# A change to a kernel

A Trainium2 kernel in Tile. Each change is traced through the code before it is run; then its result is given, and at the end why.

## The inputs

From the reference program:

~~~python
D_MODEL = 1024
BATCH = 1
SEQ = 1024
DEPTH = 1
PLE_DIM = 256
HEAD_DIM = 64
FOX_HEADS = 8
SB_HEADS = 8
FOX_WIDTH = FOX_HEADS * HEAD_DIM
SB_WIDTH = SB_HEADS * HEAD_DIM
D_FF = 2816
Q_BLOCK = 128
EPS = 1e-6
FORGET_BIAS_INIT = 2.0
IN_SIZES = (FOX_WIDTH, FOX_WIDTH, FOX_WIDTH, FOX_HEADS, SB_WIDTH, SB_WIDTH, SB_WIDTH, D_MODEL, D_MODEL)
IN_WIDTH = 3 * FOX_WIDTH + FOX_HEADS + 3 * SB_WIDTH + 2 * D_MODEL
kernel_name = "hybrid_fox_stickbreak_macaron_ple"
_drawn_inputs = setup_inputs
def setup_inputs(seed: int = 0) -> dict:
    key = jax.random.key(seed)
    ks = jax.random.split(key, 24)
    def w(k, shape, fan_in):
        return jax.random.normal(k, shape, jnp.float32) * (fan_in ** -0.5)
    def gain(k, shape):
        return 1.0 + 0.05 * jax.random.normal(k, shape, jnp.float32)
    L = DEPTH
    return {
        "x": jax.random.normal(ks[0], (BATCH, SEQ, D_MODEL), jnp.float32),
        "p": jax.random.normal(ks[1], (DEPTH, BATCH, SEQ, PLE_DIM), jnp.float32),
        "ffn1_norm": gain(ks[2], (L, D_MODEL)),
        "ffn1_w_gate": w(ks[3], (L, D_MODEL, D_FF), D_MODEL),
        "ffn1_w_up": w(ks[4], (L, D_MODEL, D_FF), D_MODEL),
        "ffn1_w_down": w(ks[5], (L, D_FF, D_MODEL), D_FF),
        "mix_norm": gain(ks[6], (L, D_MODEL)),
        "w_in": w(ks[7], (L, D_MODEL, IN_WIDTH), D_MODEL),
        "forget_bias": FORGET_BIAS_INIT + 0.1 * jax.random.normal(ks[8], (L, FOX_HEADS), jnp.float32),
        "q_norm": gain(ks[9], (L, HEAD_DIM)),
        "k_norm": gain(ks[10], (L, HEAD_DIM)),
        "w_branch_fox": w(ks[11], (L, FOX_WIDTH, D_MODEL), FOX_WIDTH),
        "w_branch_sb": w(ks[12], (L, SB_WIDTH, D_MODEL), SB_WIDTH),
        "w_out": w(ks[13], (L, D_MODEL, D_MODEL), D_MODEL),
        "ffn2_norm": gain(ks[14], (L, D_MODEL)),
        "ffn2_w_gate": w(ks[15], (L, D_MODEL, D_FF), D_MODEL),
        "ffn2_w_up": w(ks[16], (L, D_MODEL, D_FF), D_MODEL),
        "ffn2_w_down": w(ks[17], (L, D_FF, D_MODEL), D_FF),
        "ple_norm": gain(ks[18], (L, D_MODEL)),
        "w_ple_gate": w(ks[19], (L, D_MODEL, D_MODEL), D_MODEL),
        "w_ple_proj": w(ks[20], (L, PLE_DIM, D_MODEL), PLE_DIM),
    }
def setup_inputs(seed=0):
    import zlib
    import numpy as np
    out = dict(_drawn_inputs(seed))
    spreads = {}
    factors = {'ffn1_norm': 2.688,
     'forget_bias': 33.536,
     'q_norm': 7.221,
     'k_norm': 7.121,
     'ffn2_norm': 3.37,
     'ple_norm': 56.208}
    for name, (base, spread) in spreads.items():
        noise = np.random.default_rng([zlib.crc32(name.encode()), seed]).standard_normal(out[name].shape)
        drawn = base * np.exp(spread * noise) if base else spread * noise
        out[name] = __import__('jax').numpy.asarray(drawn.astype(out[name].dtype))
    for name, factor in factors.items():
        out[name] = (out[name] * factor).astype(out[name].dtype)
    return out
~~~

## The kernel

This version passes the check below. Parts that the changes do not touch are left out, as marked.

~~~python
from contextlib import ExitStack
from itertools import chain as seq, islice
import types
import concourse.bass as bass
import concourse.tile as tile
from concourse import mybir
from concourse._compat import with_exitstack
from concourse.masks import make_identity
F32 = mybir.dt.float32
F32R = mybir.dt.float32r
BF16 = mybir.dt.bfloat16
AF = mybir.ActivationFunctionType
# ... lines 13 to 15 left out
P = 128
S = 1024
# ... lines 18 to 22 left out
HD = 64
# ... lines 24 to 26 left out
PSUM = {"sc": 3, "pt": 2, "av": 1, "pf": 2}
BUFS = {"X": 2, "H": 4, "RAW": 2, "WH": 3, "WL": 3, "T": 6, "GF": 2, "RN": 2,
        "Q": 2, "KH": 2, "KL": 2, "Y": 2, "PT": 4}
# ... lines 30 to 37 left out
):
    nc = tc.nc
    cp = ctx.enter_context(tc.tile_pool(name="const", bufs=1))
    st = ctx.enter_context(tc.tile_pool(name="stats", bufs=4))
    sb = ctx.enter_context(tc.tile_pool(name="sb", bufs=2))
    pp = ctx.enter_context(tc.tile_pool(name="pp", bufs=2, space=bass.MemoryType.PSUM))
    dp = ctx.enter_context(tc.tile_pool(name="dram", bufs=1, space=bass.MemoryType.DRAM))
    uid = [0]
    def nm(s):
        uid[0] += 1
        return f"{s}_{uid[0]}"
    def slot(tag, shape, dt=F32):
        pad = -shape[-1] % 16
        t = sb.tile([*shape[:-1], shape[-1] + pad], dt, tag=tag, bufs=BUFS[tag], name=nm(tag))
        return t[:, :, :shape[-1]] if pad else t
    def stat(shape, tag, bufs=4):
        return st.tile(shape, F32, tag=tag, bufs=bufs, name=nm(tag))
    ring = [0, 0, 0]
    def bank(tag):
        return pp.tile([P, 512], F32, tag=tag, bufs=PSUM[tag], name=nm("ps"))
    def ps1():
        ring[0] += 1
        return bank(("pt", "pf", "pt", "pf")[ring[0] % 4])
    def ps2():
        ring[1] += 1
        return bank(("sc", "sc", "sc", "av")[ring[1] % 4])
    last = {}
    manual = [False]
    def pe(ins):
        order("pe", ins)
    def order(key, ins):
        prev = last.get(key)
        if prev is not None and not manual[0]:
            tc.add_manual_dep(ins.ins, prev.ins.name, NOSYNC, reason="order")
        last[key] = ins
    def f(ap):
        return ap.bitcast(F32)
    def run(steps):
        for _ in steps:
            pass
    def weave(steps, side):
        done = 0
        for _ in steps:
            done += 1
            for call in side.pop(done, ()):
                call()
        assert not side
    def split(hi, lo, src, eng_hi, eng_lo, ordered=False):
        a = nc.scalar.copy(hi, src) if eng_hi is nc.scalar else eng_hi.tensor_copy(hi, src)
        b = eng_lo.tensor_sub(lo, src, f(hi))
        if ordered:
            order("act" if eng_hi is nc.scalar else "dve", a)
            order("dve", b)
# ... lines 91 to 100 left out
    def wsplit(raw, nk, n, tags=("WH", "WL"), eng_lo=nc.gpsimd):
        hi = whigh(raw, nk, n, tags[0])
        return hi, wlow(raw, hi, nk, n, tags[1], eng_lo)
    def whigh(raw, nk, n, tag):
        hi = slot(tag, [P, nk, n], F32R)
        order("wh", nc.scalar.copy(hi[:], raw[:]))
        return hi
    def wlow(raw, hi, nk, n, tag, eng_lo=nc.gpsimd):
        lo = slot(tag, [P, nk, n], F32R)
        if nk == 1:
            parts = [(slice(None), slice(None), slice(i * n // 2, (i + 1) * n // 2)) for i in range(2)]
        else:
            parts = [(slice(None), slice(i * nk // 2, (i + 1) * nk // 2)) for i in range(2)]
        for part in parts:
            ins = eng_lo.tensor_sub(lo[part], raw[part], f(hi[part]))
            if eng_lo is nc.gpsimd:
                order("wl", ins)
# ... lines 118 to 135 left out
    yd = dp.tile([8, 2, P, S], F32, name="y_pairs")
# ... lines 137 to 139 left out
    def scratch():
        return {"t": [slot("PT", [P, 2, 512]) for _ in range(2)], "n": 0}
    def norm_begin(X, i, half, q, tags=("Q", "Q", "KH", "KH")):
        return {"x": X, "g": gains[:, i, :], "half": half, "q": q, "tags": tags, "w": {}}
    def norm_sq(N, k, eng=nc.gpsimd):
# ... lines 145 to 153 left out
        add = lambda eng: eng.tensor_add(N["acc"], N["acc"], d)
        if eng is None:
            return lambda: add(nc.vector)
        add(eng)
    def norm_sum(N, ps):
        acc = N.pop("acc")
# ... lines 160 to 166 left out
    def norm_row(N, ps):
        rs = N.pop("r")
# ... lines 169 to 180 left out
    def norm_high(N, k):
        if "B" not in N:
            N["B"] = [slot("H", [P, 2, 4, 512], F32R) for _ in range(2)]
        nc.scalar.copy(N["B"][k // 4][:, 0, k % 4, :], N["x"][:, k, :])
# ... lines 185 to 189 left out
    def spread(gB):
        ones = slot("T", [1, P])
        nc.vector.memset(ones[:], 1.0)
        banks = [bank("sc") for _ in range(2)]
# ... lines 194 to 198 left out
    def busy(n):
        if not zero:
            zero.append(slot("T", [P, 512], BF16))
            nc.vector.memset(zero[0][:], 0.0)
            return
        ps = bank("av")
        for _ in range(n):
            pe(nc.tensor.matmul(ps[:], zero[0][:, 0:P], zero[0][:], start=True, stop=True))
    def rows_stat(N, t, tag, first=False):
# ... lines 208 to 214 left out
        else:
            nc.gpsimd.tensor_scalar(ss[:], ss[:], EPS, None, ALU.add)
        nc.gpsimd.tensor_tensor(rs[:], ss[:], mhalf[:, 0:1], ALU.pow)
    def rows_mul(N, t):
        nc.vector.scalar_tensor_tensor(N["h"][t][:], N["x"][:, t, :], N["r"].pop(t)[:], N["g"][:], ALU.mult, ALU.mult)
# ... lines 220 to 224 left out
    def rows_high(N, t, new_bank):
        cs = slice(t * P, (t + 1) * P)
        N["v"] = N.get("v", {})
        N["v"][t] = [turn(N["h"][t], b, new_bank()) for b in range(2)]
        for b in range(2):
            nc.scalar.copy(N["B"][b][:, 0, :, cs], N["v"][t][b])
    def rows_low(N, t):
        cs = slice(t * P, (t + 1) * P)
        for b, v in enumerate(N["v"].pop(t)):
            nc.vector.tensor_sub(N["B"][b][:, 1, :, cs], v, f(N["B"][b][:, 0, :, cs]))
# ... lines 235 to 272 left out
    def up_step(N, X, dst, F, i, t):
# ... lines 274 to 282 left out
        elif i == 5:
            if t == 0:
                norm_sum(N[0], bank("pt"))
            elif t == 2:
                norm_row(N[0], bank("pf"))
# ... lines 288 to 291 left out
        elif i == 6:
            finished(X, dst, 1, t)
            if t == 0:
                norm_mul(N[0], 7)
                N[0]["q"]["t"].append(slot("Y", [P, 2, 512]))
# ... lines 297 to 299 left out
            N[0]["adds"].append(norm_sq(N[1], t, None))
            for k in ((0, 1, 2), (3, 4), (5, 6), (7,))[t]:
                norm_low(N[0], k)
            if t == 3:
                for add in N[0].pop("adds"):
                    add()
    def up_first(N, F):
# ... lines 307 to 310 left out
        norm_sum(N[1], bank("sc"))
# ... lines 312 to 317 left out
        norm_row(N[1], bank("av"))
# ... lines 319 to 335 left out
    UP_TAGS = {"raw": {0: ("GF", "RN"), 1: ("WH", "WH"), 2: ("RAW", "RAW"), 3: ("WH", "WH"), 4: ("KH", "KL")}, "sum": {1: "WH", 2: "KL", 3: "KL"}, "hl": ("WL", "WL", "WL", "KL") + ("PT",) * 4 + ("WL", "WL", "WL", "PT"), "B": HOMES}
# ... lines 337 to 346 left out
    def make_down(wdown, hid, chunks, scale, sum_tags):
# ... lines 348 to 354 left out
        def wd_block(c, k, dh, tags):
            out = []
            for (j0, j1), tag in zip(pairs(c), tags):
                t = slot(tag, [P, 2, 512])[:, 0:j1 - j0, :]
                nc.sync.dma_start(t, wdown[k][:, j0:j1, dh * 512:dh * 512 + 512])
                out.append(t)
# ... lines 361 to 375 left out
        def load_hid(c, i, held=None):
            raw = A_[c, i] = []
            tags = (("GF", "RN"), ("KH", "KL"), ("Q", "Q"))[(7 * c + i) % 3]
            for (j0, j1), tag in zip(pairs(c), tags):
                if held is not None and j1 == chunks[c][1]:
# ... lines 381 to 383 left out
                raw.append(t)
            if held is not None:
                raw.append(held)
# ... lines 387 to 393 left out
        def prep(c, i):
            wt = D_[c, *((0, 0), (1, 0), ("t2",), ("t1",), (1, 1), (0, 1), (1, 0))[i]]
            for which, src in ((1, wt), (0, A_.pop((c, i), ()))):
# ... lines 397 to 406 left out
        def product(c, i, X):
            g = 0 if i in (0, 2, 5, 6) else 1
            fresh = i in (0, 1, 3)
            if fresh:
                groups[g] = [bank(t) for t in (("sc", "sc", "sc", "av"), ("pt", "pf", "pt", "pf"))[g]]
            act, wt = OP.pop((c, i))
# ... lines 413 to 420 left out
            def evict(t):
# ... lines 422 to 424 left out
                else:
                    nc.vector.scalar_tensor_tensor(xs, groups[g][t][:], scale, xs, ALU.mult, ALU.add)
# ... lines 427 to 439 left out
    def make_up(N, src, nm_, tags, first_fn, first_done=None, over=None):
# ... lines 441 to 447 left out
        def part(n, m):
            r = W[n]["r"]
            one, two = slice(0, P), slice(P, 256)
# ... lines 451 to 453 left out
        def plain(f_, half, parts=(0, 1), out=True):
            if parts[0] == 0:
                bank_of["plain", f_] = bank(("pt", "pf")[f_])
            ps = bank_of["plain", f_]
            i = 12 * parts[0]
            for kh in parts:
# ... lines 460 to 466 left out
        def silu(f_, half):
            if 0 not in E:
                E[0] = [slot(t, [P, 2, 512]) for t in ("GF", "RN")]
            nc.scalar.activation(E[0][f_][:, half, :], bank_of.pop(("plain", f_))[:], first_fn)
# ... lines 471 to 483 left out
        def prep(n, m, eng=nc.vector):
# ... lines 485 to 488 left out
            tag = tags["hl"][k] if k < len(tags["hl"]) else tags.get("cycle", ("WL", "WL", "WL", "Q", "Q", "PT"))[k % 6]
# ... lines 490 to 499 left out
        def product(n, m, cols=slice(0, 512)):
            key = (n, {1: "b", 6: "b", 7: "b", 4: "b", 2: "a", 5: "d", 3: "d"}[m])
            if m in (1, 2, 5):
                bank_of[key] = bank({"b": "sc", "a": "pt", "d": "pf"}[key[1]])
# ... lines 504 to 527 left out
        def pieces(m, a, j):
            t = B[m]
            if not isinstance(t, list):
                return [(slice(0, 4), cut(t, a, j))]
            if rows():
                return [(slice(2 * i, 2 * i + 2), t[2 * a + i][:, :, j * P:(j + 1) * P]) for i in range(2)]
            return [(slice(0, 1), t[2 * a + j // 2][:, j % 2:j % 2 + 1, :])]
        def high(m, j, src):
            for ks, hi in pieces(m, 0, j):
                nc.scalar.copy(hi, src[:, ks] if len(src.shape) == 3 and src.shape[1] > 1 else src)
        def low(m, j, src, eng=nc.vector):
            for (ks, hi), (_, lo) in zip(pieces(m, 0, j), pieces(m, 1, j)):
                eng.tensor_sub(lo, src[:, ks] if src.shape[1] > 1 else src, f(hi))
# ... lines 541 to 554 left out
        def combo_a(j):
# ... lines 556 to 559 left out
            if rows():
                C["w", j] = slot(tags["w"][j], [P, 2, 4, P])
                for i in range(2):
                    C["turn"] = C.get("turn", 0) + 1
                    nc.scalar.copy(w(j, i), turn(N[1]["h"][j], i, bank(("pf", "av", "pf", "sc", "pt", "av", "pt", "sc")[C["turn"] - 1])))
# ... lines 565 to 631 left out
    def ffn(N, wg, wu, wd, resid, hid, tags, entry, tail):
# ... lines 633 to 639 left out
        def evict(n, m, ps):
            up, j = n % 2, n // 2
            if m == 1:
                E[n] = [slot(t, [P, 2, 512]) for t in tags.get("E", {}).get(n, (("GF", "RN"), ("Y", "Y"))[up])]
            e1, e2 = E[n]
            if m == 1:
                nc.scalar.copy(e1[:, 0, :], ps[:])
            elif m == 6:
                nc.scalar.copy(e1[:, 1, :], ps[:])
            elif m == 7:
                nc.scalar.copy(e2[:, 1, :], ps[:])
# ... lines 651 to 676 left out
        down = make_down(wdown, hid, [(0, 4), (4, 7), (7, 11)], 0.5, ("Y", "PT"))
        manual[0] = True
        with tc.manual_schedule():
            U.evict = evict
            entry(U)
            for s, (n, m) in enumerate(seqn):
# ... lines 683 to 686 left out
                if n % 2 and m == (4 if n == 1 else 3) and n < nm_ - 1:
                    hidden_sums(n, ("PT", "PT"))
# ... lines 689 to 700 left out
            X = [slot("X", [P, KD, 512]) for _ in range(2)][::-1]
# ... lines 702 to 707 left out
            for s, (c, i) in enumerate(steps):
# ... lines 709 to 728 left out
                for t in range(4):
# ... lines 730 to 733 left out
                    if final:
                        tail.step(i, t)
# ... lines 736 to 763 left out
    def add_load(cell, fn):
        cell["i"] = len(loads)
        loads.append([cell, fn])
    def weights(cell, ahead=2):
        for i in range(cell["i"] + ahead):
# ... lines 769 to 771 left out
        return cell["w"]
    def fill_bank():
        return bank("pf")
    def wide_bank():
        ring[2] += 1
        return bank(("pf", "sc", "av", "sc", "pf", "sc")[ring[2] % 6])
    def v_units(col, extra, cell, new_bank=fill_bank):
        n = 256 + extra
        add_load(cell, lambda: mix_nat([(col, col + n)], NAT))
        def unit(t):
            weights(cell)
            if t == 0:
                cell["v"] = slot("X", [P, NT, 4, P], F32R)
            ps = new_bank()
            yield from nat_steps(ps, t, cell["w"], n, hT)
            v2 = cell["v"]
            src = ps[:, :256].rearrange("p (h d) -> p h d", h=4)
            split(v2[:, t, :, 0:HD], v2[:, t, :, HD:P], src, nc.scalar, nc.vector)
# ... lines 790 to 792 left out
    def fox_qk_units(pair, cell, tags=NAT, sq_tag="PT", new_bank=fill_bank):
        add_load(cell, lambda: mix_nat([(FQ + pair * P, FQ + pair * P + P), (FK + pair * P, FK + pair * P + P)], tags))
        def unit(t):
            weights(cell)
            if t == 0:
                cell["n"] = [slot("RN", [P, 4, 2, 2, HD]) for _ in range(2)]
                cell["ss"] = [stat([P, 4, 4], "qkss", 4) for _ in range(2)]
            half, q = divmod(t, 4)
            ps = new_bank()
            yield from nat_steps(ps, t, cell["w"], 256, hT)
            N = cell["n"][half]
# ... lines 804 to 806 left out
            nc.scalar.copy(N[:, q].rearrange("p h s d -> p s h d"), src)
            nc.vector.reduce_sum(cell["ss"][half][:, q, :], sq[:].rearrange("p (g d) -> p g d", g=4), axis=AX.X)
            if q == 3:
                ss = cell["ss"][half][:].rearrange("p a b -> p (a b)")
                nc.vector.tensor_scalar(ss, ss, 1.0 / HD, EPS, ALU.mult, ALU.add)
                nc.gpsimd.tensor_tensor(ss, ss, mhalf[:], ALU.pow)
                nv = N[:].rearrange("p a h s d -> p (a h s) d")
                nc.gpsimd.tensor_mul(nv, nv, ss.unsqueeze(2).broadcast_to([P, 16, HD]))
# ... lines 815 to 817 left out
    def fill_stacks(stacks, ps, cs, gain=None):
        Q, KH, KL = stacks
        a, b = slice(0, HD), slice(HD, P)
        if gain is None:
            nc.scalar.copy(KH[:, cs], ps[:])
            nc.vector.tensor_sub(KL[:, cs], ps[:], f(KH[:, cs]))
        else:
            nc.scalar.activation(KH[:, cs], ps[:], AF.Copy, scale=gain[:])
            nc.vector.scalar_tensor_tensor(KL[:, cs], ps[:], gain[:], f(KH[:, cs]), ALU.mult, ALU.subtract)
        for dst, src in ((Q[a, cs], KH[a, cs]), (Q[b, cs], KL[a, cs]), (KH[a, cs], KH[b, cs]), (KL[a, cs], KL[b, cs])):
            nc.sync.dma_start(f(dst), f(src))
    def fox_stack_units(cell, hh, out_cell, new_bank=fill_bank, pause=1.5):
        def unit(half):
            if half == 0:
                out_cell["st"] = new_stacks()
            cs = slice(half * 512, half * 512 + 512)
            N = cell["n"][half]
# ... lines 835 to 838 left out
            fill_stacks(out_cell["st"], ps, cs, gqk)
            yield pause
        return [(0.436 + pause, unit(0)), (0.436 + pause, unit(1))]
    def sb_stack_units(head, out_cell):
        c0 = head * HD
        add_load(out_cell, lambda: wload([kp(win)[:, :, SQ + c0:SQ + c0 + HD], kp(win)[:, :, SK + c0:SK + c0 + HD]], KD, P))
        def unit(half):
# ... lines 846 to 848 left out
            ps = bank("pf")
            yield from feat_steps(ps, half, out_cell["w"])
            fill_stacks(out_cell["st"], ps, slice(half * 512, half * 512 + 512))
        return [(24 * 0.216, unit(0)), (24 * 0.216, unit(1))]
    raw_gates = []
    def g_units(m, new_bank=fill_bank, raw=False):
        cell = {}
        if raw:
            raw_gates.append(m)
        add_load(cell, lambda: wload([kp(win)[:, :, GFOX + m * P:GFOX + m * P + P]], KD, P))
        def unit(half):
            ps = new_bank()
            yield from feat_steps(ps, half, weights(cell))
            g = slot("PT", [P, 512])
            order("act", nc.scalar.copy(g[:], ps[:]) if raw else nc.scalar.activation(g[:], ps[:], AF.Sigmoid))
            nc.sync.dma_start(gd[m, :, half * 512:half * 512 + 512], g[:])
        return [(24 * 0.216, unit(0)), (24 * 0.216, unit(1))]
    def p_units(d, pT, new_bank):
        cell = {}
        add_load(cell, lambda: wload([kp(w_ple_proj[0])[:, :, d * 512:d * 512 + 512]], 2, 512))
        def fetch():
            weights(cell, 1)
            for k in range(2):
                pT[k] = slot("RAW", [P, S])
                nc.sync.dma_start(pT[k][:], p[0, 0, k * P:(k + 1) * P, :])
            return
            yield
        def operand(k):
            if k == 0:
                pT["t"] = slot("X", [P, 2, 2, S], F32R)
            split(pT["t"][:, k, 0, :], pT["t"][:, k, 1, :], pT[k][:], nc.scalar, nc.vector)
            return
            yield
        def unit(t):
            w = weights(cell)
            ps = new_bank()
            m, half = divmod(t, 2)
            n = 0
            for a, b in ((0, 0), (1, 0), (0, 1)):
                for k in range(2):
                    pe(nc.tensor.matmul(ps[:], w[b][:, k, m * P:(m + 1) * P], pT["t"][:, k, a, half * 512:half * 512 + 512], start=(n == 0), stop=(n == 5)))
                    n += 1
                    yield 0.216
            if half == 0:
                cell["o"] = slot("PT", [P, 2, 512])
            o = cell["o"]
            nc.scalar.copy(o[:, half, :], ps[:])
            if half:
                nc.sync.dma_start(pd[4 * d + m], o[:].rearrange("p h n -> p (h n)"))
        units = [(6 * 0.216, unit(t)) for t in range(NT)]
        return [(0.0, fetch())] + [(0.0, operand(k)) for k in range(2)] + units if d == 0 else units
    def forget_logs(wk):
        bB = stat([P, NH], "fbias", 1)
        nc.sync.dma_start(bB[:], forget_bias[0].partition_broadcast(P))
        y = lfs[:]
        nc.vector.tensor_add(y, y, bB[:].unsqueeze(1).broadcast_to([P, NT, NH]))
        y = lfs[:].rearrange("p a b -> p (a b)")
        e, d, s, s2, acc = (wk[:, i, :] for i in range(5))
        nc.scalar.activation(e, y, AF.Abs)
        nc.scalar.activation(e, e, AF.Exp, scale=-1.0)
        nc.vector.tensor_scalar(d, e, 2.0, None, ALU.add)
        nc.vector.reciprocal(d, d)
        nc.vector.tensor_mul(s, e, d)
        nc.vector.tensor_mul(s2, s, s)
        nc.vector.tensor_scalar(acc, s2, 2.0 / 17, 2.0 / 15, ALU.mult, ALU.add)
        for i in range(6, -1, -1):
            nc.vector.tensor_mul(acc, acc, s2)
            nc.vector.tensor_scalar(acc, acc, 2.0 / (2 * i + 1), None, ALU.add)
        nc.vector.tensor_mul(acc, acc, s)
        nc.vector.scalar_tensor_tensor(y, y, 0.0, acc, ALU.min, ALU.subtract)
        run = wk[:, 5, :].rearrange("p (a b) -> p a b", a=NT)
        nc.vector.tensor_copy(run[:, 0, :], lfs[:, 0, :])
        for i in range(1, NT):
            nc.vector.tensor_add(run[:, i, :], run[:, i - 1, :], lfs[:, i, :])
        return run
    def forget_sums(run):
        to = slot("GF", [P, 2, P])
        tri, ones = to[:, 0, :], to[:, 1, :]
        nc.gpsimd.memset(ones, 1.0)
        nc.gpsimd.affine_select(tri, ones, [[1, P]], ALU.is_ge, 0.0, base=0, channel_multiplier=-1)
        ps = [bank("sc"), bank("sc")]
        for i in range(NT):
            o = ps[i // 4][0:NH, (i % 4) * P:(i % 4 + 1) * P]
            if i:
                pe(nc.tensor.matmul(o, run[:, i - 1, :], ones, start=True, stop=False))
            pe(nc.tensor.matmul(o, lfs[:, i, :], tri, start=(i == 0), stop=True))
        fs = slot("PT", [NH, 2, 512])
        for i in range(2):
            nc.scalar.activation(fs[:, i, :], ps[i][0:NH, :], AF.Copy, scale=-1.0)
        nc.sync.dma_start(fd[:], fs[:].rearrange("p a b -> p (a b)"))
    def seg(n):
        return (1, n) if n <= 512 else (2, n // 2)
    def scan(*args):
        order("dve", nc.vector.tensor_tensor_scan(*args))
    def pop(upto=None):
        n = 1 + (len(pend) > 5)
        while pend and (n if upto is None else pend[0][:2] <= upto):
# ... lines 946 to 954 stand in the diff
        fox = step["fox"]
        def row(i):
            n = (i + 1) * P
            na, w = seg(n)
            d0 = n - P
            T = slot("T", [P, S])
            if fox:
                m = stat([P, 3], "m")
                l = stat([P, 1], "l")
                fb = step["fb"]["t"]
                nc.gpsimd.tensor_add(T[:, d0:n], fb[:, d0:n], mask_fox[:])
                nm_ = 0
            else:
                G = slot(("GF", "RN")[i % 2], [P, S])
            for a in range(na) if fox else range(na - 1, -1, -1):
                c0, c1 = a * w, (a + 1) * w
                ps = bank("sc")
                q = Q[:, i * P:(i + 1) * P]
                pe(nc.tensor.matmul(ps[:, :w], q, KH[:, c0:c1], start=True, stop=False))
                pe(nc.tensor.matmul(ps[:, :w], q, KL[:, c0:c1], start=False, stop=True))
                if fox:
                    for x0, x1, add in ((c0, min(c1, d0), fb), (max(c0, d0), c1, T)):
                        if x0 < x1:
                            nc.vector.tensor_tensor_reduce(T[:, x0:x1], add[:, x0:x1], ps[:, x0 - c0:x1 - c0], -1.0, m[:, nm_ - 1:nm_] if nm_ else 3e38, ALU.add, ALU.min, m[:, nm_:nm_ + 1])
                            nm_ += 1
                else:
                    nc.scalar.activation(G[:, c0:c1], ps[:, :w], AF.Sigmoid, scale=-(HD ** -0.5))
                    nc.scalar.activation(T[:, c0:c1], ps[:, :w], AF.Sigmoid, scale=HD ** -0.5)
            if fox:
                nc.scalar.activation(T[:, :n], T[:, :n], AF.Exp, bias=m[:, nm_ - 1:nm_], scale=-1.0, accum_out=l[:])
                nc.vector.reciprocal(l[:], l[:])
                nc.gpsimd.tensor_mul(T[:, :n], T[:, :n], l[:].broadcast_to([P, n]))
            else:
                nc.gpsimd.affine_select(T[:, d0:n], T[:, d0:n], [[-1, P]], ALU.is_ge, 0.0, base=-1, channel_multiplier=1)
                def part(kp, T=T, G=G, n=n, d0=d0):
                    c0 = kp * 256
                    c1 = min(c0 + 256, n)
                    z0 = max(c0, 1)
                    if c1 == n:
                        z1 = max(d0, 1)
                        g = G[:, z1:n][:, ::-1]
                        scan(g, g, mask_sb[:, z1 - d0:P][:, ::-1], 1.0, ALU.mult, ALU.max)
                        if z0 < d0:
                            g = G[:, z0:d0][:, ::-1]
                            scan(g, g, g, G[:, d0:d0 + 1], ALU.mult, ALU.bypass)
                        c1 = n - 1
                    else:
                        g = G[:, z0:c1][:, ::-1]
                        scan(g, g, g, G[:, c1:c1 + 1], ALU.mult, ALU.bypass)
                    nc.gpsimd.tensor_mul(T[:, c0:c1], T[:, c0:c1], G[:, c0 + 1:c1 + 1])
                pend.extend((step["id"], -kp, lambda kp=kp, part=part: part(kp)) for kp in range(step["c"], -1, -1))
                pend.sort(key=lambda e: e[:2])
            step["pr"].append(T)
            fill()
        for i in (2 * step["c"], 2 * step["c"] + 1):
            pop((step["id"] - 2, 0))
            pop()
            flush()
            row(i)
            yield
    def apply(step, fill):
        c = step["c"]
        v2 = step["v"]["v"]
        hd = step["head"] % 4
        av = bank("av")
        pts = {}
        def transposes(kpair):
            width = 512 if kpair < c else 384
            ps = bank("pt")
            for kb in (2 * kpair, 2 * kpair + 1):
                for j in range(2):
                    if kb == 2 * c + 1 and j == 0:
                        continue
                    col = (kb % 2) * 256 + (j * P if kb < 2 * c + 1 else 0)
                    pe(nc.tensor.transpose(ps[:, col:col + P], step["pr"][j][:, kb * P:(kb + 1) * P], identf[:]))
            pt = slot("PT", [P, 2, 512], F32R)
            high = nc.scalar.copy(pt[:, 0, :width], ps[:, :width])
            if not step["fox"]:
                order("act", high)
            pts[kpair] = pt
            def low():
                ins = nc.vector.tensor_sub(pt[:, 1, :width], ps[:, :width], f(pt[:, 0, :width]))
                if not step["fox"]:
                    order("dve", ins)
            return low
        def values(kpair):
            pt = pts[kpair]
            mm = []
            for kb in (2 * kpair, 2 * kpair + 1):
                for b in range(2):
                    c0 = (kb % 2) * 256
                    if kb < 2 * c + 1:
                        mm.append((av[:, 0:256], v2[:, kb, hd, :], pt[:, b, c0:c0 + 256]))
                    else:
                        mm.append((av[:, P:256], v2[:, kb, hd, :], pt[:, b, c0:c0 + P]))
            if kpair == c:
                mm = [mm[0], mm[2], mm[3], mm[1]]
            for i, (o, lh, r) in enumerate(mm):
                pe(nc.tensor.matmul(o, lh, r, start=(kpair == c and i == 0), stop=(kpair == 0 and i == 3)))
        def turn_and_scan(kpair):
            low = transposes(kpair)
            pop()
            pop((step["id"], 2 - kpair))
            low()
            flush()
            fill()
        pop((step["id"], 1 - c))
        turn_and_scan(c)
        yield
        for kpair in range(c - 1, -1, -1):
            turn_and_scan(kpair)
            if kpair + 2 <= c:
                values(kpair + 2)
            yield
        if c:
# ... lines 1070 to 1095 stand in the diff
    def mix_start():
        mx["v"], mx["qk"] = {}, {}
        mx["u1"] = v_units(FV + 256, NH, mx["v"], wide_bank)
        tags = (("T", "Y"), ("T", "Y"))
        mx["u2"] = fox_qk_units(FOX_PAIRS[0], mx["qk"], tags, "KH", wide_bank)
        q0 = FOX_PAIRS[0] * P
        pieces = [[kp(win)[:, 4 * kh:4 * kh + 4, a:a + n] for a, n in cols] for cols in (((FV + 256, 256 + NH),), ((FQ + q0, P), (FK + q0, P))) for kh in range(2)]
        raws = {}
        N, Xs = [], []
        def gate_out(n, i, e):
            nc.sync.dma_start(gd[2 * n + i].rearrange("p (h n) -> p h n", h=2), e[:])
        def load_qk(i):
            if i == 0:
                raws["qk"] = [wraw_load(pieces[2 + kh], 4, 256, ("KH", "KL")[kh]) for kh in range(2)]
        cycle = ("WL", "WL", "WL", "Q", "Q", "PT")
        hl = ["WL", "WL", "WL", "KL"] + ["PT"] * 4 + ["WL", "WL", "WL", "PT"]
        hl += [cycle[k % 6] for k in range(12, 7 * NG - 6)] + ["WL", "WH", "WH", "Q"]
        tags_g = {"raw": UP_TAGS["raw"], "sum": UP_TAGS["sum"], "hl": hl,
                  "B": {"12": "H", 3: "H", 5: "X", 6: ("T",) * 4, 7: ("T", "T", "Y", "Y"), 4: "X"}}
        F = make_up(N, lambda n: kp(win)[:, :, GFOX + n * 256:GFOX + n * 256 + 256], NG, tags_g, AF.Sigmoid, gate_out, load_qk)
        E = F.E
        def evict(n, m, ps):
            if m == 1:
                E[n] = [slot(t, [P, 2, 512]) for t in ("GF", "RN")]
            e1, e2 = E[n]
            if m == 1:
                nc.scalar.copy(e1[:, 0, :], ps[:])
            elif m == 6:
                nc.scalar.copy(e1[:, 1, :], ps[:])
            elif m == 7:
                nc.scalar.copy(e2[:, 1, :], ps[:])
                nc.vector.tensor_add(e2[:, 1, :], e2[:, 1, :], F.bank_of[n, "d"][:])
                nc.scalar.activation(e2[:, 1, :], e2[:, 1, :], AF.Sigmoid)
            elif m == 2:
                nc.vector.tensor_add(e1[:, 0, :], e1[:, 0, :], ps[:])
            elif m == 3:
                nc.vector.tensor_add(e1[:, 1, :], e1[:, 1, :], ps[:])
                nc.scalar.activation(e1[:], e1[:], AF.Sigmoid)
                gate_out(n, 0, e1)
            elif m == 4:
                nc.scalar.activation(e2[:, 0, :], ps[:], AF.Sigmoid)
                gate_out(n, 1, e2)
        F.evict = evict
        def begin(i, X):
            if not Xs:
                Xs.extend(X)
            up_begin(N, X, 0, F, i)
        def end():
            up_first(N, F)
            seqn = up_order(NG)
            L = len(seqn)
            for s, (n, m) in enumerate(seqn):
                evict(n, m, F.product(n, m))
                F.begin(s)
                if s + 4 < L:
                    F.prep(*seqn[s + 4])
                if s == L - 16:
                    raws["v"] = [wraw_load(pieces[kh], 4, 256 + NH, "PT") for kh in range(2)]
                elif s == L - 5:
                    mx["v"]["w"] = [wsplit(raws["v"][kh], 4, 256 + NH, ("T", "WL")) for kh in range(2)]
                elif s == L - 2:
                    mx["qk"]["w"] = [wsplit(raws["qk"][kh], 4, 256, tags[kh]) for kh in range(2)]
            for cell in loads[:2]:
                cell[1] = None
            B0, B1 = N[0]["B"], (F.B["12"], F.B[3])
            hT.extend([lambda a, k: B0[k // 4][:, a, k % 4, :], lambda a, k: B1[k // 4][:, a, k % 4, :]])
            for _, g in mx["u1"]:
                run(g)
        return types.SimpleNamespace(begin=begin, step=lambda i, t: up_step(N, Xs, xd, F, i, t), end=end)
    def attention():
        fox_pairs = FOX_PAIRS
        vf1, vf0, vs0, vs1 = mx["v"], {}, {}, {}
        qk = [mx["qk"]] + [{} for _ in range(3)]
        stacks = [{} for _ in range(16)]
        def fst(h, *to):
# ... lines 1171 to 1173 left out
        def run_all(units):
            for _, g in units:
                run(g)
        def mix(u, v):
            k = len(v) // len(u)
            r = []
            for i, a in enumerate(u):
                r.append(a)
                r += v[i * k:(i + 1) * k if i < len(u) - 1 else len(v)]
            return r
        u1, u2 = mx["u1"], mx["u2"]
        pT = {}
        turn_ = [0]
        def any_bank():
            turn_[0] += 1
            return (ps1, ps2)[turn_[0] % 2]()
        p0, p1 = p_units(0, pT, any_bank), p_units(1, pT, any_bank)
        wk = slot("KL", [P, 6, NT * NH])
        sums = forget_logs(wk)
        run_all(p0[:1] + u2)
        forget_sums(sums)
        f0 = fst(0, any_bank)
        run_all(f0[:1] + p0[1:7] + f0[1:] + p0[7:] + p1)
        qk1, vx = fox_qk_units(fox_pairs[1], qk[1]), v_units(FV, 0, vf0)
        uq2, g12 = fox_qk_units(fox_pairs[2], qk[2]), g_units(12, raw=True)
        uq3, vy = fox_qk_units(fox_pairs[3], qk[3]), v_units(SV, 0, vs0)
        g13, s8, s9 = g_units(13, raw=True), sst(8), sst(9)
        vz, s10, s11 = v_units(SV + 256, 0, vs1), sst(10), sst(11)
        s12, g14, s13 = sst(12), g_units(14), sst(13)
        s14, g15, s15 = sst(14), g_units(15), sst(15)
        fox_branch = fox_branch_units()
        f = [fst(h) for h in range(1, 8)]
        fill = [mix(f[0], qk1[:7]),
                qk1[7:] + vx[:1] + f[1][:1] + vx[1:4] + f[1][1:],
                mix(f[2], vx[4:] + uq2[:3]),
                uq2[3:] + g12[:1] + f[3][:1] + g12[1:] + f[3][1:],
                mix(f[4], uq3[:6]),
                uq3[6:] + vy[:1] + f[5][:1] + vy[1:4] + f[5][1:],
                mix(f[6], vy[4:] + g13[:1]),
                g13[1:] + s8,
                s9 + vz[:2],
                vz[2:5] + s10,
                vz[5:] + s11,
                s12 + g14[:1],
                g14[1:] + s13,
                s14 + g15[:1],
                s15[:1] + g15[1:] + s15[1:],
                fox_branch[:5]]
        fbs = [{} for _ in range(8)]
        def load_fb(h):
            if h < 8:
                head = fox_pairs[h // 2] * 2 + h % 2
                fbs[h]["t"] = slot("GF", [P, S])
                nc.sync.dma_start(fbs[h]["t"][:], fd[head].partition_broadcast(P))
        load_fb(0)
        ys = {}
        prev = []
        for h in range(16):
            fox = h < 8
            if h % 2 == 0:
                idx = fox_pairs[h // 2] if fox else 4 + (h - 8) // 2
                ys[h // 2] = {"t": slot("Y", [P, S]), "idx": idx}
            head = ys[h // 2]["idx"] % 4 * 2 + h % 2
            v = (vf1, vf0, vs0, vs1)[h // 4]
            load_fb(h + 1)
            total = sum(u[0] for u in fill[h])
            state = [0.0, 0.0, 0]
            share = (0.27, 0.19, 0.27, 0.27)
            gens = [u[1] for u in fill[h]]
            def take(last=False):
                state[0] += total * share[state[2]] / (7, 8, 5, 6)[state[2]]
                while gens and (last or state[1] < state[0]):
                    cost = next(gens[0], None)
                    if cost is None:
                        gens.pop(0)
                    else:
                        state[1] += cost
            for c in range(4):
                load_y(*Y_AT.get((h, c), ()))
                step = {"fox": fox, "c": c, "head": head, "st": stacks[h], "v": v, "y": ys[h // 2], "last": h == 15, "id": 4 * h + c}
                if fox:
                    step["fb"] = fbs[h]
                state[2] = c
# ... lines 1257 to 1262 stand in the diff
                prev.append(step)
            take(True)
# ... lines 1265 to 1271 stand in the diff
            cs = slice(half * 512, half * 512 + 512)
            split(yT[1][0][:, 3, cs], yT[1][1][:, 3, cs], yt[:, cs], nc.scalar, nc.vector)
    yT = []
    A = []
    Y_AT = {(13, 0): (0, 0, range(4)), (14, 2): (0, 1, range(4)), (15, 0): (1, 0, range(4, 6)), (15, 1): (1, 1, range(4, 6)), (15, 2): (1, 0, (6,)), (15, 3): (1, 1, (6,))}
    def load_y(g=None, b=None, ks=()):
        if g is None:
            return
        if len(yT) == g:
            yT.append([None, None])
        if yT[g][b] is None:
            yT[g][b] = slot("H" if g or b else "X", [P, 4, S], F32R)
        for k in ks:
            nc.sync.dma_start(f(yT[g][b][:, k % 4, :]), yd[k, b])
    def branch_steps(ps, g, m, half, w):
        i = 0
        for k in range(4):
            for a, b in ((0, 0), (0, 1), (1, 0)):
                pe(nc.tensor.matmul(ps[:], w[a][:, k, :], yT[g][b][:, k, half * 512:half * 512 + 512], start=(i == 0), stop=(i == 11)))
                i += 1
                yield 0.216
    def gated(dst, ps, gate, m, half):
        nc.sync.dma_start(dst, gd[gate * KD + m, :, half * 512:half * 512 + 512])
        nc.vector.tensor_mul(dst, dst, ps[:])
    def fox_branch_units():
        cells = [{} for _ in range(5)]
        for m in range(5):
            add_load(cells[m], lambda m=m: wload([kp(w_branch_fox[0])[:, :, m * P:(m + 1) * P]], 4, P))
        def unit(m, half):
            if half == 0:
                A.append(slot(("Q", "KH", "KL", "Y", "GF")[m], [P, S]))
            a = A[m]
            ps = bank("pf")
            yield from branch_steps(ps, 0, m, half, weights(cells[m]))
            gated(a[:, half * 512:half * 512 + 512], ps, 0, m, half)
        return [(12 * 0.216, unit(m, half)) for m in range(5) for half in range(2)]
    N = []
    xs = x[0].rearrange("(k p) n -> k p n", p=P)
    def first_entry(F):
        X = [slot("X", [P, 4, D]) for _ in range(2)]
        def load_x(t):
            nc.sync.dma_start(X[t // 4][:, t % 4, :], x_rows[0, t * P:(t + 1) * P, :])
        load_x(0)
        nc.scalar.activation(stat([P, 1], "ss")[:], mhalf[:, 0:1], AF.Silu)
        gB = slot("PT", [P, D])
        nc.scalar.dma_start(gB[0:1, :], ffn1_norm[0].unsqueeze(0))
        N.append(rows_begin(X[0], gB))
        N.append(rows_begin(X[1], gB))
        N[0]["B"] = [slot("H", [P, 2, 4, 512], F32R) for _ in range(2)]
        busy(0)
        busy(8)
        spread(N[0]["g"])
        for t in range(1, 4):
            load_x(t)
        F.load(0)
        for t in range(4, NT):
            load_x(t)
        F.load(1)
        for i, gain in enumerate((mix_norm, ffn2_norm, ple_norm)):
            nc.sync.dma_start(gains[:, i, :], gain[0])
        for t in range(4):
            rows_stat(N[0], t, ("PT", "WL", "WL", "PT")[t], True)
            rows_mul(N[0], t)
        busy(10)
        rows_high(N[0], 0, ps1)
        rows_high(N[0], 1, ps1)
        rows_low(N[0], 0)
        F.prep(0, 1)
        rows_high(N[0], 2, ps2)
        rows_low(N[0], 1)
        rows_high(N[0], 3, ps2)
        rows_low(N[0], 2)
        rows_stat(N[1], 0, "Y")
        rows_low(N[0], 3)
        F.prep(0, 2)
        rows_stat(N[1], 1, "Y")
        F.plain(0, 0, (0,))
        rows_mul(N[1], 0)
        rows_stat(N[1], 2, "PT")
        rows_mul(N[1], 1)
        F.prep(0, 5)
        rows_stat(N[1], 3, "PT")
# ... lines 1354 to 1396 left out
    tags = {"raw": {1: ("KH", "KL")}, "sum": {}, "w": ("Q", "Q", "KH", "KL"), "E": {3: ("T", "T")}, "hl": ("WL", "WL", "WL", "WH") + ("PT",) * 4 + ("WL", "WL", "WL", "PT", "WL", "WL", "WL", "WH", "Q", "PT"), "B": {"12": "X", 3: ("T",) * 4, 5: "H", 6: "H", 7: "X", 4: "X"}}
    ffn(N, ffn1_w_gate, ffn1_w_up, ffn1_w_down, xs, ad[0], tags, first_entry, mix_start())
    gqk = cp.tile([P, 1], F32, name="gqk")
    nc.sync.dma_start(gqk[0:HD, :], q_norm[0].unsqueeze(1))
    nc.sync.dma_start(gqk[HD:P, :], k_norm[0].unsqueeze(1))
    nc.vector.tensor_scalar(gqk[0:HD, :], gqk[0:HD, :], HD ** -0.5, None, ALU.mult)
# ... lines 1403 to 1406 left out
    for m in range(5, KD):
        w = wload([kp(w_branch_fox[0])[:, :, m * P:(m + 1) * P]], 4, P)
        A.append(slot(("RN", "Q", "KH")[m - 5], [P, S]))
        for half in range(2):
            ps = bank(("sc", "sc", "sc", "pf", "pt", "pf")[2 * (m - 5) + half])
            run(branch_steps(ps, 0, m, half, w))
            gated(A[m][:, half * 512:half * 512 + 512], ps, 0, m, half)
    oproj = make_down(w_out[0].rearrange("(j k p) n -> k p j n", k=2, p=P), od, [(0, 4)], 1.0, ("WH", "PT"))
    Xm = [slot("X", [P, KD, 512]) for _ in range(2)][::-1]
# ... lines 1416 to 1423 left out
    for m in range(KD):
# ... lines 1425 to 1430 left out
        if m == 4:
            oproj.wd_block(0, 0, 0, ("Y", "Y"))
# ... lines 1433 to 1444 left out
        if m % 2 and m < KD - 1:
            nc.sync.dma_start(od[m // 2, :, 1:3, :], g[:])
            block_sums(od[m // 2], gs[m - 1], g, ("PT", "PT"))
        w = nw
    N = []
    def second_entry(F):
# ... lines 1451 to 1455 left out
        s12 = block_sums(od[3], gs[6], gs[7], ("PT", "PT"), nc.vector)
# ... lines 1457 to 1480 left out
    def ple_start():
        N, Xs, T = [], [], {}
        tags_p = {"raw": UP_TAGS["raw"], "sum": UP_TAGS["sum"], "hl": UP_TAGS["hl"], "cycle": ("WL", "WL", "WL", "PT", "PT", "PT"),
# ... lines 1484 to 1487 left out
        def finish(n, i, h=slice(0, 2), cols=slice(0, 512), add_in_dma=True):
            e = E[n][i][:, h, cols]
            nc.vector.tensor_mul(e, e, T[n, i][:, h, cols])
            if add_in_dma:
                nc.gpsimd.dma_start(e, xe[2 * n + i].rearrange("p (h n) -> p h n", h=2)[:, h, cols], accum_op=ALU.add)
# ... lines 1493 to 1495 left out
        def store(n, i, h=slice(0, 2), cols=slice(0, 512)):
# ... lines 1497 to 1499 left out
        h0, h1 = slice(0, 1), slice(1, 2)
        def evict(n, m, ps):
            if m == 1:
                E[n] = [slot(t, [P, 2, 512]) for t in ({2: ("Y", "Y"), 3: ("KH", "KH")}.get(n, ("GF", "RN")))]
            e1, e2 = E[n]
            if m == 1:
                nc.scalar.copy(e1[:, 0, :], ps[:])
            elif m == 6:
                nc.scalar.copy(e1[:, 1, :], ps[:])
            elif m == 7:
                nc.scalar.copy(e2[:, 1, :], ps[:])
# ... lines 1511 to 1516 left out
            elif m == 3:
                nc.vector.tensor_add(e1[:, 1, :], e1[:, 1, :], ps[:])
                hs = h1 if n == 3 else slice(0, 2)
# ... lines 1520 to 1523 left out
        late = (slice(0, 512), False)
        AT = {6: [(fetch, 1, 0, "Q"), (fetch, 1, 1, "WH")], 7: [(finish, 0, 0)], 8: [(finish, 0, 1), (fetch, 3, 0, "Q", True), (fetch, 2, 1, "T")],
              9: [(fetch, 3, 0, "T"), (fetch, 3, 1, "KL", True)], 10: [(finish, 1, 0)], 11: [(finish, 1, 1), (fetch, 3, 1, "Q"), (store, 0, 0)], 12: [(store, 0, 1)],
              13: [(finish, 2, 1), (fetch, 2, 0, "RAW"), (fetch, 2, 0, "RAW", True)], 14: [(finish, 3, 0, h0, *late), (store, 1, 0)], 15: [(store, 1, 1)],
              16: [(finish, 3, 1, h1, *late)], 17: [(store, 2, 1), (finish, 2, 0, slice(0, 2), *late), (finish, 3, 0, h1, *late)]}
# ... lines 1529 to 1532 left out
        def end():
# ... lines 1534 to 1544 left out
            for cols in (slice(0, 256), slice(256, 512)):
# ... lines 1546 to 1548 left out
        return types.SimpleNamespace(begin=begin, step=lambda i, t: up_step(N, Xs, xe, F, i, t), end=end)
# ... lines 1550 to 1554 left out
def kernel(**inputs):
# ... lines 1556 to 1562 left out
    for name in _INS:
# ... lines 1564 to 1570 left out
        args.append(nc.dram_tensor(f"in_{name}_dram", a.shape, _mybir.dt.from_np(a.dtype), kind="ExternalInput").ap())
    for i, (shape, dtype) in enumerate(_OUTS):
        dt = _mybir.dt.from_np(_np.dtype(dtype))
        args.append(nc.dram_tensor(f"out_{i}_dram", shape, dt, kind="ExternalOutput").ap())
# ... lines 1575 to 1579 left out
~~~

## The check

Each version is built for the chip and then run in the instruction-level simulator with its race detector on. The run must end, and the outputs must be finite and agree with the reference within bounds. A version can fail by a data race, a semaphore race, a deadlock, NaN or inf, wrong values, a read of memory that it has not written, or a refusal by the build. The simulator fills memory that was never written with NaN and refuses most reads of bytes that still belong to an earlier tile. Tile gives a tile its slot at its first write; tiles of one tag take their slots in the order in which the code first writes them, while other ready work may be reordered; a deadlock over slots is found when the kernel is built. The race detector takes semaphore waits and drains, with what follows from them, as order. Queue order serves between TensorE's matmuls and transposes, except in the row-tile case below; on another engine it does not order a compute instruction's write after an earlier compute instruction's read, whatever the distance. It also counts as data races, when nothing orders them, two engines on one PSUM bank and 32-partition quadrant, reads included; two matmuls from different row tiles of one tiling mode into one bank and quadrant; and two Pool instructions in which different Q7 cores both read or both write the same 16 partitions, the cores being counted from each operand's start partition. A wait on an engine's compute instruction covers its earlier compute instructions. Most reads of SBUF or PSUM bytes last written under another tensor's name are refused, padding included.

## Change 1, to the kernel above

~~~diff
--- before.py
+++ after.py
@@ -946,9 +946,13 @@
             pend.pop(0)[2]()
             n -= 1
     pend, late = [], []
+    held = []
     def flush():
-        while late:
-            late.pop(0)()
+        for call in [late.pop(0) for _ in late[:]]:
+            call()
+    def settle():
+        while held:
+            held.pop(0)()
     def scores(step, fill):
         step["pr"] = []
         Q, KH, KL = step["st"]["st"]
@@ -1070,26 +1074,30 @@
             values(1)
         fill()
         fill()
-        values(0)
         Y = step["y"]
         hh = step["head"] % 2
         ys = Y["t"][hh * HD:(hh + 1) * HD, c * 256:(c + 1) * 256]
-        nc.scalar.copy(ys, av[HD:P, :256])
         def add():
             ins = nc.vector.tensor_add(ys, av[0:HD, :256], ys)
             if not step["fox"]:
                 order("dve", ins)
             if hh == 1 and c % 2 and not step["last"]:
-                cs = slice(c // 2 * 512, c // 2 * 512 + 512)
-                hi = slot("PT", [P, 512], F32R)
-                a = nc.scalar.copy(hi[:], Y["t"][:, cs])
-                b = nc.vector.tensor_sub(Y["t"][:, cs].bitcast(F32R), Y["t"][:, cs], f(hi[:]))
-                if not step["fox"]:
-                    order("act", a)
-                    order("dve", b)
-                nc.sync.dma_start(yd[Y["idx"], 0][:, cs], f(hi[:]))
-                nc.sync.dma_start(yd[Y["idx"], 1][:, cs], Y["t"][:, cs])
-        late.append(add)
+                late.append(parts)
+        def parts():
+            cs = slice(c // 2 * 512, c // 2 * 512 + 512)
+            hi = slot("PT", [P, 512], F32R)
+            a = nc.scalar.copy(hi[:], Y["t"][:, cs])
+            b = nc.vector.tensor_sub(Y["t"][:, cs].bitcast(F32R), Y["t"][:, cs], f(hi[:]))
+            if not step["fox"]:
+                order("act", a)
+                order("dve", b)
+            nc.sync.dma_start(yd[Y["idx"], 0][:, cs], f(hi[:]))
+            nc.sync.dma_start(yd[Y["idx"], 1][:, cs], Y["t"][:, cs])
+        def rest():
+            values(0)
+            nc.scalar.copy(ys, av[HD:P, :256])
+            late.append(add)
+        held.append(rest)
     FOX_PAIRS = [2, 3, 0, 1]
     mx = {}
     NG = 6
@@ -1257,6 +1265,7 @@
                 rows = scores(step, take)
                 turns = apply(prev.pop(0), take) if len(prev) == 2 else iter(())
                 next(rows)
+                settle()
                 run(islice(turns, (1, 2, 1, 1)[c]))
                 run(rows)
                 run(turns)
@@ -1265,7 +1274,9 @@
         rest = seq(*[g for _, g in fox_branch[5:]])
         for step in prev:
             run(apply(step, lambda: run(islice(rest, 6))))
-        flush()
+            settle()
+        while late:
+            flush()
         run(rest)
         yt = ys[7]["t"]
         for half in range(2):
~~~

### Trace

1. The diff, hunk by hunk.
 - `held = []` is added, a second queue beside `late`.
 - `flush` now runs a snapshot of `late`; a call appended while it runs waits for the next flush.
 - `settle` drains `held`.
 - In `apply`, `values(0)` and `nc.scalar.copy(ys, av[HD:P, :256])` leave the generator body and move into `rest`, queued on `held`. They touch the `av` bank (tag "av", `PSUM["av"]` = 1), `pts[0]` (tag "PT", 4 slots), the `v2` tile (tag "X", 2 slots) and `ys` (tag "Y", 2 slots).
 - `add` is queued on `late` from inside `rest`. The high/low split and the two stores to `yd` become `parts`, queued by `add`.
 - The main loop calls `settle()` after `next(rows)`.
 - The closing loop calls `settle()` after each `run(apply(...))`, and `while late: flush()` replaces one `flush()`.

2. `flush` and `parts`. Could `parts` be lost or run before `add`? `add` appends `parts` during a snapshot, so it stays in `late` and runs at a later `flush`, after `add`. At the end, `while late: flush()` takes two passes if needed. `parts` reads `Y["t"][:, cs]`, whose halves come from both heads and both values of c; all of those were emitted earlier. This order closes.

3. Reads of `yd` by `load_y`. `(15, 2): (1, 0, (6,))` reads pair 6, which belongs to heads 12 and 13. Step (13,3) is applied during (14,1), settled in (14,2), its `add` is flushed inside the first `turn_and_scan` of that trip, and `parts` goes out at the next flush, well before (15,2). Pairs 4 and 5, read from (15,0), are older still. The writes precede the reads in the code, so Tile tracks the dependence.

4. The tile `v2`, tag "X". Does the later `values(0)` hold a slot past the write of the next "X" tile? `load_y` at (13,0) writes a new "X" tile, which needs the tile of heads 8 to 11 released. Step (11,3) is applied at (12,1) and settled at (12,2), before (13,0). For `vz` in `fill[8]`, the units stand behind `s9`, whose cost is 2 * 24 * 0.216 = 10.4. Trips c = 0 and c = 1 of head 8 release only 0.27 + 0.19 = 0.46 of the total, and `settle()` for (7,3) comes in (8,2). With `vz[:2]` at no more than 24 * 0.216 each, the total is at most 20.7, so those two trips cover at most 9.5, short of `s9`'s end; a trip can overshoot by one step only. The first `vz` write therefore comes after (8,1). The first fill call of (8,2) adds one seventh of 0.27, at most 0.8, which ends near 10.3 and does not reach the write at a unit's end. This closes.

5. The tile `pts[0]`, tag "PT". Between its last transposes and `rest` come the two `fill()` calls, which already preceded `values(0)`, and the fill at the end of one `row`. One slot of four is held, and the others can rotate. No stall is shown.

6. The bank "av" in the main loop. Take (2,0): `prev` holds (1,2) and (1,3). `turns = apply(prev.pop(0), take)` makes a generator, whose body has not started, so `av = bank("av")` has not run. `next(rows)` uses "sc" and the printed fill users default to "pf". `settle()` then emits the old step's `values(0)`, the copy, and `late.append(add)`. Only then does `islice(turns, ...)` start the new body. Its first `turn_and_scan(c)` ends with `flush()`, which emits `add`, the last reader of the old bank. The new bank's first matmul comes after: for c = 1, `values(1)` stands after that; for c = 2 and 3, `values(c)` follows the third `turn_and_scan`; for c = 0, it sits in the next `rest`. All accessors of the old tile precede the new tile's first write. The main loop closes.

7. The "av" bank at the loop's exit. Does anything settle the last trip's `rest`? In trip (15,3), `prev` is [(15,1), (15,2)], and `prev.pop(0)` is (15,1). `settle()` runs before `run(turns)`, so it drains the `rest` of (15,0). `run(turns)` then completes `apply` of (15,1), and its last line, `held.append(rest)`, leaves one entry. `prev.append(step)` gives [(15,2), (15,3)]; `take(True)` only drains fills. No `settle()` stands before `for step in prev:`.

8. The first closing trip, (15,2), c = 2. `av = bank("av")` names a new tile. The body runs `turn_and_scan(2)`, then `turn_and_scan(1)` with 1 + 2 > 2 so no values, then `turn_and_scan(0)` followed by `values(2)`, then `values(1)` under `if c:`. `values(2)` has `start=(kpair == c and i == 0)`: this is the first write of the new "av" tile. Only after the generator ends does `settle()` run, and its first call is the `rest` of (15,1): `values(0)` into the old "av" tile, the copy from it, and later `add`.

9. Can the new tile get a slot? The old tile of (15,1), c = 1, was first written by its `values(1)`, so it holds the single "av" slot. It is released after all its accessors: its `values(0)`, the scalar copy and `add`. The new tile's first matmul must wait for that release. Could the scheduler move the old `values(0)` ahead? Every matmul goes through `pe(...)`, and `order` does `tc.add_manual_dep(ins.ins, prev.ins.name, NOSYNC, reason="order")`, so the old `values(0)` depends on the chain that includes the new `values(2)`. If `manual[0]` were still set, inside a `tc.manual_schedule()` region, code order would hold the same sequence. The cycle is: new `values(2)` waits for the slot, the slot waits for the old `values(0)`, and the old `values(0)` stands behind new `values(2)` on TensorE.

10. Does another buffer break the cycle? `PSUM = {"sc": 3, "pt": 2, "av": 1, "pf": 2}` fills all 8 banks, which the Trainium skill gives as the whole of a partition's PSUM, and "av" has just one. The second closing trip (15,3) starts after `settle()` has emptied `held`; its own order is sound up to that point, and `add` is flushed in its first `turn_and_scan`. Only the (15,1) to (15,2) handover is broken.

11. Weighing. The steady-state handover, the "PT" and "X" holds and the `yd` reads close. The leftover `rest` of (15,1) against the next "av" tile is certain on every schedule, because the order is fixed by the dependence chain and the tag has one slot. The build's slot allocation should meet it before any simulation, so no wrong value or race can appear first. The forecast is a deadlock over the "av" slot.

Verdict before the run: it deadlocks (chance of passing: 4 in 100).

### Result

The version deadlocked.

~~~text
DeadlockException: Deadlock detected!
Tile X_2002_13321 (needed by I-13432, InstDMACopy from kernel.py::241) is waiting for a slot of tag 'X' of pool 'sb' (bufs=2); all of that tag's slots are held by X_1480_10222, X_1755_11906.
Tile Y_2042_13526 (needed by I-13527, InstDMACopy from kernel.py::359) is waiting for a slot of tag 'Y' of pool 'sb' (bufs=2); all of that tag's slots are held by Y_1821_12275, Y_1966_13057.
Tile WH_1991_13247 (needed by I-13248, InstTensorCopy from kernel.py::106) is waiting for a slot of tag 'WH' of pool 'sb' (bufs=3); all of that tag's slots are held by WH_1950_12959, WH_1969_13061, WH_1985_13209.
Tile ps_1958_13010 (needed by I-13072, InstMatmult from kernel.py::1057) is waiting for a slot of tag 'av' of pool 'pp' (bufs=1); all of that tag's slots are held by ps_1944_12939.
Tile RAW_2005_13325 (needed by I-13326, InstDMACopy from kernel.py::98) is waiting for a slot of tag 'RAW' of pool 'sb' (bufs=2); all of that tag's slots are held by RAW_1990_13245, RAW_1996_13283.
Tile Q_2038_13515 (needed by I-13516, InstDMACopy from kernel.py::1430) is waiting for a slot of tag 'Q' of pool 'sb' (bufs=2); all of that tag's slots are held by Q_1891_12662, Q_1993_13252.
Tile T_2046_13562 (needed by I-13563, InstDMACopy from kernel.py::1430) is waiting for a slot of tag 'T' of pool 'sb' (bufs=6); all of that tag's slots are held by T_1940_12918, T_1952_12968, T_2004_13323, T_2008_13332, T_2016_13375, T_2024_13423.
If the tiles on a line above must be live at the same time, raise bufs= for their tag or give some of them another tag.
  line 1586, in kernel: with _tile.TileContext(nc) as tc:
~~~

## Trying a fix

Steps 7 to 9 found it. Likely by its position, the 'av' line names the handover: ps_1958_13010, of (15,2), waits at I-13072, a matmul in `values`, while ps_1944_12939, of (15,1), keeps the only slot. The repair must settle (15,1) before `for step in prev:`.

~~~diff
--- before.py
+++ after.py
@@ -1272,4 +1272,5 @@
                 prev.append(step)
             take(True)
+        settle()
         rest = seq(*[g for _, g in fox_branch[5:]])
         for step in prev:
~~~

The added `settle()` emits the last `values(0)` and the copy of (15,1); its `add` leaves at the first `flush` of the (15,2) body, before `values(2)` writes the new bank. The existing `settle()` in the loop serves (15,2) and (15,3). No tile is added. The other waiting instructions all have numbers above I-13072, which suggests that they merely stood behind it. A race or wrong value in the longer-held main loop could still appear, but none is evident. Chance of passing: 89 in 100.

The patched version passed the check.

The run confirms that the patched version builds and agrees with the reference; it was not run on a chip. The patch cures the fault and keeps the main-loop deferral; only the `rest` of (15,1) now goes out directly after the main loop. The tries' "must settle (15,1) before `for step in prev:`" is too narrow: a `settle()` inside that loop, before `run(apply(...))`, also precedes `values(2)`.

## Why change 1 failed

The rule is that the last accessors of a one-slot tile must be able to run before the next tile's first write; it follows from `PSUM["av"]` and from the order that `pe` records.

Before the change, `values(0)` and the copy stood inside `apply`. Only `add` was left over, and a `flush()` emitted it before the next step's first write of its "av" tile: in the main loop the one in `scores`, in the closing loop the one in the first `turn_and_scan`.

On a chip. The build stops while the instructions are being ordered, so no program exists and nothing reaches a chip.

The trace in hindsight. Steps 7 to 9 decided the case, and they hold.

Step 4 is false at "The first fill call of (8,2) adds one seventh of 0.27, at most 0.8, which ends near 10.3": `state[2]` is 2, so the divisor in `(7, 8, 5, 6)` is 5. The share is 0.054 of 20.7, about 1.1, ending near 10.6, past `s9`'s 10.4. A `vz` unit may start, but its "X" write stands after its matmuls, so the conclusion holds. The costs of `s9` and `vz` rest partly on left-out lines.

Step 5 is incomplete at "come the two `fill()` calls": after trip c = 3, `take(True)` now falls in between too. So do the `fill()` inside `turn_and_scan(0)` and, in trip c = 2, the second row's fill, as they did before the change.

Step 6 is false at "ends with `flush()`": a `fill()` follows it in `turn_and_scan`. The old `add` is still emitted before the new bank's first matmul.

Step 9 allows for the recorded order and for a `tc.manual_schedule()` region; the reset of `manual[0]` is left out. The patched version keeps the main-loop deferral and passes, which settles the doubts of steps 4 to 6 for the check.

To carry over. When work on a one-slot tag is deferred to a drain in the next loop trip, check the handover at loop exit: the leftover call must be able to run before the first write of the tag's next tile. Where a recorded order keeps both in code order, as `pe` does here, it must be emitted before that write.
